# A change to a kernel

A Trainium2 kernel in raw Bass for eight cores. Each change is traced through the code before it is run; then its result is given, and at the end why.

## The inputs

From the reference program:

~~~python
D_MODEL = 2048
BATCH = 1
SEQ = 8192
DEPTH = 1
POOL_GROUPS = 4
POOL_WINDOWS = (2, 4, 8, 16)
POOL_GROUP_W = 192
POOL_W = POOL_GROUPS * POOL_GROUP_W
ATTN_HEADS = 6
HEAD_DIM = 128
ATTN_W = ATTN_HEADS * HEAD_DIM
IDX_HEADS = 4
IDX_DIM = 64
TOPK_MAX = 256
Q_BLOCK = 128
MEM_LEN = 256
XATTN_HEADS = 4
XATTN_W = XATTN_HEADS * HEAD_DIM
N_BRANCH = 3
N_GROUPS = 4
EXPERTS_PER_GROUP = 4
N_EXPERTS = N_GROUPS * EXPERTS_PER_GROUP
EXPERT_FF = 512
TOPK_EXPERT = 2
ROPE_THETA = 10000.0
NORM_EPS = 1e-6
IN_COLS = POOL_W + 3 * ATTN_W + IDX_HEADS * IDX_DIM + IDX_DIM + IDX_HEADS + XATTN_W + N_BRANCH * D_MODEL
def setup_inputs(seed: int = 0) -> dict:
    key = jax.random.key(seed)
    ks = jax.random.split(key, 24)
    f32 = jnp.float32
    L = DEPTH
    def nrm(k, shape, fan_in):
        return jax.random.normal(k, shape, f32) * (fan_in ** -0.5)
    def gain(k, shape):
        return 1.0 + 0.05 * jax.random.normal(k, shape, f32)
    return {
        "x": jax.random.normal(ks[0], (BATCH, SEQ, D_MODEL), f32),
        "mem": jax.random.normal(ks[1], (BATCH, MEM_LEN, D_MODEL), f32),
        "positions": jnp.broadcast_to(jnp.arange(SEQ, dtype=jnp.int32), (BATCH, SEQ)),
        "g_mix": gain(ks[2], (L, D_MODEL)),
        "w_in": nrm(ks[3], (L, D_MODEL, IN_COLS), D_MODEL),
        "b_gate": 0.02 * jax.random.normal(ks[4], (L, N_BRANCH * D_MODEL), f32),
        "w_pool_grp": nrm(ks[5], (L, POOL_GROUPS, POOL_GROUP_W, POOL_GROUP_W), POOL_GROUP_W),
        "pool_scale": gain(ks[6], (L, POOL_W)),
        "q_norm_g": gain(ks[7], (L, HEAD_DIM)),
        "k_norm_g": gain(ks[8], (L, HEAD_DIM)),
        "g_mem": gain(ks[9], (L, D_MODEL)),
        "w_mem_kv": nrm(ks[10], (L, D_MODEL, 2 * XATTN_W), D_MODEL),
        "xq_norm_g": gain(ks[11], (L, HEAD_DIM)),
        "xk_norm_g": gain(ks[12], (L, HEAD_DIM)),
        "w_pool_out": nrm(ks[13], (L, POOL_W, D_MODEL), POOL_W),
        "w_attn_out": nrm(ks[14], (L, ATTN_W, D_MODEL), ATTN_W),
        "w_cross_out": nrm(ks[15], (L, XATTN_W, D_MODEL), XATTN_W),
        "w_o": nrm(ks[16], (L, D_MODEL, D_MODEL), D_MODEL),
        "g_ffn": gain(ks[17], (L, D_MODEL)),
        "w_router_group": nrm(ks[18], (L, D_MODEL, N_GROUPS), D_MODEL),
        "w_router_expert": nrm(ks[19], (L, D_MODEL, N_EXPERTS), D_MODEL),
        "w_e_gate": nrm(ks[20], (L, N_EXPERTS, D_MODEL, EXPERT_FF), D_MODEL),
        "w_e_up": nrm(ks[21], (L, N_EXPERTS, D_MODEL, EXPERT_FF), D_MODEL),
        "w_e_down": nrm(ks[22], (L, N_EXPERTS, EXPERT_FF, D_MODEL), EXPERT_FF),
    }
~~~

## The kernel

This version passes the check below. Parts that the changes do not touch are left out, as marked.

~~~python
import numpy as np
from contextlib import ExitStack
import concourse.bass as bass
import concourse.mybir as mybir
from concourse.bass_utils import run_bass_kernel_spmd
F32 = mybir.dt.float32
BF16 = mybir.dt.bfloat16
I32 = mybir.dt.int32
U8 = mybir.dt.uint8
AF = mybir.ActivationFunctionType
ALU = mybir.AluOpType
AX = mybir.AxisListType
NCORES = 8
D = 2048
# ... lines 15 to 23 left out
VW = 132
# ... lines 25 to 27 left out
SCALE = float(128 ** -0.5)
GRP = 256
# ... lines 30 to 45 left out
def build(NS):
    S = 1024 * NS
    NT = S // 128
    NOWN = NS * 128
    NTOK = NOWN + 128
# ... lines 51 to 53 left out
    def din(name, shape, dt=F32):
        return nc.dram_tensor(name, list(shape), dt, kind="ExternalInput").ap()
# ... lines 56 to 63 left out
    mem = din("mem", [256, D])
# ... lines 65 to 91 left out
    KT_scr = nc.dram_tensor("KT_scr", [S // GRP, 128, 6 * GRP], BF16, kind="Internal").ap()
    V_scr = nc.dram_tensor("V_scr", [S // GRP, 128, 2 * 6 * VW], BF16, kind="Internal").ap()
# ... lines 94 to 96 left out
    hT_scr = nc.dram_tensor("hT_scr", [128, KC, NTOK], BF16, kind="Internal").ap()
    aT_scr = nc.dram_tensor("aT_scr", [128, 6, NOWN], BF16, kind="Internal").ap()
    W_scr = nc.dram_tensor("W_scr", [NE * 128, WROW], BF16, kind="Internal").ap()
    h2_scr = nc.dram_tensor("h2_scr", [NOWN, D], BF16, kind="Internal").ap()
    def sb(st, name, shape, dt=F32):
        return st.enter_context(nc.sbuf_tensor("s_" + name, list(shape), dt))
    def ps(st, name, shape, dt=F32):
        return st.enter_context(nc.psum_tensor("p_" + name, list(shape), dt))
    def sem(name):
        return es.enter_context(nc.semaphore(name))
    def kview(ap, p=128):
        return ap.rearrange("(k p) c -> p k c", p=p)
    SB_END = nc.sbuf_usable_end // 64 * 64
# ... lines 110 to 126 left out
        gp.dma_start(out=dst[q * rows:(q + 1) * rows, :], in_=src[q * rows:(q + 1) * rows, :]).then_inc(d_cast[n % 2], 16)
    identf = sb(es, "identf", [128, 128])
    identb = sb(es, "identb", [128, 128], BF16)
# ... lines 130 to 145 left out
    TC = 4
# ... lines 147 to 229 left out
        sp.dma_start(out=Gq[:, 0:128], in_=gq_d[:, :]).then_inc(d_cb, 16)
        sp.dma_start(out=Gk[:, 0:128], in_=gk_d[:, :]).then_inc(d_cb, 16)
        sp.dma_start(out=pos_i[:, 0:NS], in_=posT_own[:, :]).then_inc(d_cb, 16)
        sp.dma_start(out=pos_i[:, NS:NS + NT], in_=posT_all[:, :]).then_inc(d_cb, 16)
# ... lines 234 to 266 left out
    def b_pool(gp):
        gp.dma_start(out=WB[:], in_=w_b[:, :, :]).then_inc(d_wb_, 16)
# ... lines 269 to 275 left out
        def factors(c):
            own = c < NS // TC
            T = Town[:, c * TC:(c + 1) * TC, :] if own else Tch[c % 2][:]
# ... lines 279 to 290 left out
        def rotate(g):
            b, at = g % 2, 9 * g
            T = Town[:, g, :]
# ... lines 294 to 299 left out
            K = Qsb[b]
# ... lines 301 to 305 left out
            Q = qif[b]
# ... lines 307 to 409 left out
    def b_dve(dv):
# ... lines 411 to 416 left out
        def angles(c):
            at = 8 * c
            if c >= 1:
                dv.wait_ge(a_sin, c)
            pc = pos[:, c * TC:(c + 1) * TC].unsqueeze(2).to_broadcast([128, TC, 128])
# ... lines 422 to 481 left out
    def b_pe(pe):
# ... lines 483 to 505 left out
        def outs(g):
# ... lines 507 to 516 left out
            for h in range(4):
                m = pe.transpose(psQi[:, h * 128:(h + 1) * 128], qir[b][:, h, :, :].rearrange("p a d -> p (a d)"), identb[:])
# ... lines 519 to 533 left out
        block.sync(b_sp)
    stB.close()
# ... lines 536 to 561 stand in the diff
    kr = [sb(stC, "kr%d" % i, [128, 6, 128], BF16) for i in range(2)]
    kir = [sb(stC, "kir%d" % i, [128, 2, 64], BF16) for i in range(2)]
    KTst = [sb(stC, "KTst%d" % i, [128, 6, GRP], BF16) for i in range(2)]
    Vst = [sb(stC, "Vst%d" % i, [128, 2, 6, VW], BF16) for i in range(2)]
    zero = sb(stC, "zero", [128, 128], BF16)
    s_x = sb(stC, "s_x", [128, NT])
    s_xv = sb(stC, "s_xv", [128, 1])
    s_rs = sb(stC, "s_rs", [128, NT])
    s_k = sb(stC, "s_k", [128, NT, 6])
# ... lines 571 to 574 left out
    lo = sb(stC, "lo", [128, 1])
# ... lines 576 to 581 left out
    osb = sb(stC, "osb", [128, 6, VW])
    rden = sb(stC, "rden", [128, 6])
    attn_b = sb(stC, "attn_b", [128, 6, 128], BF16)
    aTst = sb(stC, "aTst", [128, 6, 128], BF16)
    psA = [ps(stC, "psA%d" % i, [128, 512]) for i in range(2)]
    psTr = ps(stC, "psTr", [128, 1024], BF16)
    psS = [ps(stC, "psS%d" % i, [128, 512]) for i in range(3)]
    psO = [ps(stC, "psO%d" % i, [128, 512]) for i in range(2)]
# ... lines 590 to 593 left out
    d_xT = [sem("d_xT%d" % i) for i in range(2)]
    d_tab = [sem("d_tab%d" % i) for i in range(2)]
# ... lines 596 to 602 stand in the diff
    a_x2 = sem("a_x2")
    t_mm = sem("t_mm")
# ... lines 605 to 607 left out
    g_kr = sem("g_kr")
    t_tr = sem("t_tr")
    a_tr = sem("a_tr")
    t_s = sem("t_s")
    a_s = sem("a_s")
    v_sc = sem("v_sc")
    v_th = sem("v_th")
    a_cn = sem("a_cn")
    v_mk = sem("v_mk")
    t_pv = sem("t_pv")
    a_ob = sem("a_ob")
    v_at = sem("v_at")
    a_aT = sem("a_aT")
    def w0s(s):
        return 8 * (s + 1) + LAG
    NSTEP = w0s(NS + 1)
    def window(n):
        return (n - w0s(0)) // 8 if n >= w0s(0) else -1
    def ix_units(n, cg):
# ... lines 627 to 629 left out
        k = 4 * (n - w0s(s)) + cg
        return range(min(2 * k, 2 * (s + 1)), min(2 * k + 2, 2 * (s + 1)))
    def at_units(n, cg):
        s = window(n) - 1
# ... lines 634 to 648 stand in the diff
            s = window(n)
            k = 4 * (n - w0s(s)) + cg
# ... lines 651 to 660 stand in the diff
            for g in ix_units(n, cg):
                for h in range(4):
                    ix_slot[ix0(s) + 4 * g + h] = n_s
                    n_s += 1
            for u in at_units(n, cg):
# ... lines 666 to 673 stand in the diff
            return range(0)
        return range(NITER * (w - first) // (8 - first), NITER * (w - first + 1) // (8 - first))
    def th_steps(s):
        return (12 if s else 10) + (5 if SHARE[s] else 4) * NITER
    def th0(s):
        return sum(th_steps(q) for q in range(s))
    def th_setup(s):
        return th_steps(s) - (5 if SHARE[s] else 4) * NITER
    def ac_sp(sp):
        def load_x(n):
            if n:
                sp.wait_ge(a_x2, 3 * (n - 1) + 1)
            sp.dma_start(out=xf[:], in_=x_all[n * 128:(n + 1) * 128, :]).then_inc(d_xf, 16)
        def load_tab(n):
            if n >= 2:
                sp.wait_ge(g_kr, 8 * (n - 2) + 8)
            sp.dma_start(out=tab[n % 2][:], in_=tab_scr[n]).then_inc(d_tab[n % 2], 16)
        def load_qi(s):
            if s >= 2:
                sp.wait_ge(t_s, ix_slot[ix0(s - 1) - 1] + 1)
            sp.dma_start(out=qiTs[s % 2][:].rearrange("p h t -> p (h t)"), in_=qiT_scr[s]).then_inc(d_qi[s % 2], 16)
        def load_q(s):
            if s >= 2:
# ... lines 697 to 710 stand in the diff
        load_x(1)
        load_x(2)
        begun = 0
        for n in range(NSTEP):
            s = window(n)
            if n + 3 < NT:
                load_x(n + 3)
            if 2 <= n + 1 < NT:
                load_tab(n + 1)
            if n in [w0s(q) - 2 for q in range(NS)]:
                load_qi((n + 2 - w0s(0)) // 8)
            if n in [w0s(q) + 2 for q in range(NS)]:
# ... lines 723 to 730 stand in the diff
                    sp.dma_start(out=aT_scr[:, :, (s - 2) * 128:(s - 1) * 128], in_=aTst[:]).then_inc(d_aT, 16)
# ... lines 732 to 738 stand in the diff
        sp.wait_ge(a_aT, NS)
        sp.dma_start(out=aT_scr[:, :, (NS - 1) * 128:NS * 128], in_=aTst[:]).then_inc(d_aT, 16)
        sp.wait_ge(d_aT, 16 * NS)
    def ac_pool(gp):
        def load_xT(n):
# ... lines 744 to 746 left out
        def rotate(n):
            b, at = n % 2, 8 * n
            T, K, Q = tab[b], Ksb[b], kif[b]
            gp.wait_ge(v_kn, n + 1)
            gp.wait_ge(d_tab[b], 16 * (n // 2 + 1))
            if n >= 1:
# ... lines 753 to 763 stand in the diff
            gp.tensor_tensor(out=ki2[:, 32:64], in0=Q[:, 0:32], in1=T[:, 352:384], op=ALU.mult).then_inc(g_kr, 1)
            gp.wait_ge(g_kr, at + 7)
            gp.tensor_tensor(out=kir[b][:], in0=ki1[:].unsqueeze(1).to_broadcast([128, 2, 64]), in1=ki2[:].unsqueeze(1).to_broadcast([128, 2, 64]),
                             op=ALU.add).then_inc(g_kr, 1)
        load_xT(0)
        load_xT(1)
        gp.dma_start(out=tmask[:], in_=tailmask_d[:, :]).then_inc(d_tm, 16)
        for i in range(2):
            gp.memset(Vst[i][:], 1.0).then_inc(p_v1, 1)
        for n in range(NT + 1):
            if 2 <= n + 1 < NT:
# ... lines 775 to 777 left out
            for i in range(CAST_C * n // NT, CAST_C * min(n + 1, NT) // NT):
                cast(gp, i)
        gp.wait_ge(t_mm, 4 * NT)
        for c0 in range(0, 1024, 512):
            gp.dma_start(out=Wkv[:, :, c0:c0 + 512], in_=wmkv_d[:, :, c0:c0 + 512]).then_inc(d_wkv, 16)
        gp.dma_start(out=Wxq, in_=w_xq[:, :, :]).then_inc(d_wxq, 16)
    def ac_act(ac):
# ... lines 785 to 804 left out
        def evict(n, cg):
# ... lines 806 to 809 left out
            if cg == 0:
                ac.wait_ge(a_x2, 3 * n + 3)
                if n >= 2:
                    ac.wait_ge(g_kr, 8 * (n - 2) + 8)
                ac.activation(out=Ksb[b][:, 0:3, :], in_=src[:, 0:384].rearrange("p (h d) -> p h d", h=3), func=AF.Copy, scale=rs).then_inc(a_ev, 1)
            if cg == 1:
                ac.activation(out=Ksb[b][:, 3:6, :], in_=src[:, 0:384].rearrange("p (h d) -> p h d", h=3), func=AF.Copy, scale=rs).then_inc(a_ev, 1)
            if cg == 2:
# ... lines 818 to 821 left out
                ac.activation(out=Vst[i][:, jj, 0:3, 0:128], in_=src[:, 0:384].rearrange("p (h d) -> p h d", h=3), func=AF.Copy, scale=rs).then_inc(a_ev, 1)
                ac.activation(out=kif[b][:], in_=src[:, 384:448], func=AF.Copy, scale=rs).then_inc(a_ev, 1)
            if cg == 3:
                ac.activation(out=Vst[i][:, jj, 3:6, 0:128], in_=src[:, 0:384].rearrange("p (h d) -> p h d", h=3), func=AF.Copy, scale=rs).then_inc(a_ev, 1)
        def keys_out(n):
            i, jj, half = (n // 2) % 2, n % 2, n // (NT // 2)
            ac.wait_ge(t_tr, k_tr[n] + 1)
            if n >= 4 and jj == 0:
                ac.wait_ge(d_KV[i], 32 * (n // 4))
            c0 = (n % (NT // 2)) * 128
# ... lines 832 to 847 stand in the diff
                ac.wait_ge(d_aT, 16 * s)
            ac.copy(aTst[:], psTr[:, 0:768].rearrange("p (h t) -> p h t", h=6)).then_inc(a_aT, 1)
        def relu(s, g):
            for h in range(4):
# ... lines 852 to 867 stand in the diff
                ac.wait_ge(v_at, 2 * s)
            for b in range(2):
                ac.copy(osb[:, 3 * b:3 * b + 3, :], psO[b][:, 0:3 * VW].rearrange("p (h c) -> p h c", h=3)).then_inc(a_ob, 1)
        def count(s, it):
            L, nA = 1024 * (s + 1), SHARE[s]
            ac.wait_ge(v_th, th0(s) + th_setup(s) + 5 * it + 1)
            ac.activation(out=ajunk[:, 0:nA], in_=sm[:, L - nA:L], func=AF.Sign, bias=mid[:, 0:1], scale=-1.0,
# ... lines 875 to 881 left out
        for n in range(NSTEP):
            s = window(n)
            for cg in range(4):
                k = 4 * (n - w0s(s)) + cg
                if n < NT:
                    evict(n, cg)
                if cg == 1 and 0 <= n - LAG < NT:
                    keys_out(n - LAG)
                if cg == 1 and n < NT:
                    head_squares(n)
                if cg == 2 and n < NT:
                    head_roots(n)
                if cg == 2 and n + 2 < NT:
                    squares(n + 2)
                if cg == 3 and n + 2 < NT:
                    root(n + 2)
                if cg == 3 and n < NT and n % 2 == 1:
# ... lines 899 to 907 stand in the diff
                    relu(s, g)
                for u in at_units(n, cg):
# ... lines 910 to 912 left out
            if 0 <= s < NS and SHARE[s]:
                for it in steps_of_passes(s, n - w0s(s)):
                    count(s, it)
        heads_out(NS - 1)
    def ac_dve(dv):
# ... lines 918 to 920 left out
        dv.memset(zero[:], 0.0).then_inc(v_c0, 1)
# ... lines 922 to 926 left out
        def scores(s, g):
            NG = 2 * (s + 1)
# ... lines 929 to 935 stand in the diff
                    dv.scalar_tensor_tensor(out=dst, in0=r_t[:], scalar=sgn[:, s, h:h + 1], in1=dst, op0=ALU.mult, op1=ALU.add).then_inc(v_sc, 1)
                    continue
                if g == 0 and s:
                    dv.wait_ge(v_mk, pc0(s))
                if g >= NG - 2:
# ... lines 941 to 943 left out
                    dv.scalar_tensor_tensor(out=dst, in0=r_t[:], scalar=sgn[:, s, 0:1], in1=tmask[:, tg * 512:(tg + 1) * 512],
                                            op0=ALU.mult, op1=ALU.add).then_inc(v_sc, 1)
                else:
                    dv.tensor_scalar(dst, r_t[:], sgn[:, s, 0:1], None, op0=ALU.mult).then_inc(v_sc, 1)
        def bounds(s):
            L = 1024 * (s + 1)
            t = th0(s)
            dv.wait_ge(v_sc, ix0(s + 1))
# ... lines 952 to 958 stand in the diff
                a = L - 1024 + 512 * q
                dv.wait_ge(v_th, t)
                dv.scalar_tensor_tensor(out=ttmp[:], in0=tmask[:, 512 * q:512 * (q + 1)], scalar=-2.0, in1=sm[:, a:a + 512], op0=ALU.mult, op1=ALU.add).then_inc(v_th, 1)
                dv.wait_ge(v_th, t + 1)
                dv.tensor_reduce(out=m1[:, q:q + 1], in_=ttmp[:], axis=AX.X, op=ALU.min).then_inc(v_th, 1)
                t += 2
            dv.wait_ge(v_th, t)
            dv.tensor_tensor(out=lo[:], in0=m1[:, 0:1], in1=m1[:, 1:2], op=ALU.min).then_inc(v_th, 1)
            t += 1
            if s:
                dv.tensor_reduce(out=m1[:, 2:3], in_=sm[:, 0:L - 1024], axis=AX.X, op=ALU.min).then_inc(v_th, 1)
                dv.wait_ge(v_th, t + 1)
                dv.tensor_tensor(out=lo[:], in0=lo[:], in1=m1[:, 2:3], op=ALU.min).then_inc(v_th, 1)
                t += 2
            dv.wait_ge(v_th, t)
            dv.tensor_tensor(out=w0[:], in0=hi0[:], in1=lo[:], op=ALU.subtract).then_inc(v_th, 1)
            dv.wait_ge(v_th, t + 1)
            dv.tensor_scalar(w0[:], w0[:], 1.001, 1e-6, op0=ALU.mult, op1=ALU.add).then_inc(v_th, 1)
            dv.memset(cnt[:], 0.0).then_inc(v_th, 1)
            dv.memset(csum[:], 0.0).then_inc(v_th, 1)
        def search(s, it):
            L, nA = 1024 * (s + 1), SHARE[s]
            sc = 2.0 ** -(it + 1)
            t = th0(s) + th_setup(s) + (5 if nA else 4) * it
            dv.wait_ge(v_th, t)
            dv.tensor_scalar(mid[:], w0[:], sc, lo[:, 0:1], op0=ALU.mult, op1=ALU.add).then_inc(v_th, 1)
            dv.wait_ge(v_th, t + 1)
            dv.tensor_scalar(cjunk[:, 0:L - nA], sm[:, 0:L - nA], mid[:, 0:1], None, op0=ALU.is_ge, op1=ALU.add,
                             accum_out=cnt[:, it:it + 1]).then_inc(v_th, 1)
            dv.wait_ge(v_th, t + 2)
            total, least = cnt[:, it:it + 1], 255.5
            t += 2
            if nA:
                dv.wait_ge(a_cn, sum(NITER for q in range(s) if SHARE[q]) + it + 1)
                dv.scalar_tensor_tensor(out=csum[:], in0=cntA[:, it:it + 1], scalar=-0.5, in1=total, op0=ALU.mult, op1=ALU.add).then_inc(v_th, 1)
                dv.wait_ge(v_th, t + 1)
                total, least = csum[:], 255.5 - nA / 2
                t += 1
            dv.scalar_tensor_tensor(out=gew[:], in0=total, scalar=least, in1=w0[:], op0=ALU.is_ge, op1=ALU.mult).then_inc(v_th, 1)
            dv.wait_ge(v_th, t + 1)
            dv.scalar_tensor_tensor(out=lo[:], in0=gew[:], scalar=sc, in1=lo[:], op0=ALU.mult, op1=ALU.add).then_inc(v_th, 1)
# ... lines 1000 to 1009 stand in the diff
                dv.wait_ge(v_at, 2 * s)
            dv.reciprocal(rden[:], osb[:, :, 128]).then_inc(v_at, 1)
            dv.wait_ge(v_at, 2 * s + 1)
            if s:
                dv.wait_ge(t_tr, fin_tr[s - 1] + 1)
            dv.tensor_tensor(out=attn_b[:], in0=osb[:, :, 0:128], in1=rden[:].unsqueeze(2).to_broadcast([128, 6, 128]),
                             op=ALU.mult).then_inc(v_at, 1)
        for n in range(NSTEP):
            s = window(n)
            w = n - w0s(s)
            if 1 <= n <= NT:
# ... lines 1021 to 1034 left out
    def ac_pe(pe):
        def project(n, cg):
# ... lines 1037 to 1041 left out
                pe.wait_ge(a_ev, 5 * n - 1 + cg)
            for kc in range(KC):
                m = pe.matmul(psA[cg % 2][:, 0:w], lhsT=xT[n % 2][:, kc, :], rhs=WA[:, kc, c0:c0 + w], start=(kc == 0), stop=(kc == KC - 1))
# ... lines 1045 to 1051 stand in the diff
        def keys(n):
            b = n % 2
            bank_free(k_tr[n])
            pe.wait_ge(g_kr, 8 * n + 8)
# ... lines 1056 to 1068 stand in the diff
            for h in range(6):
                m = pe.transpose(psTr[:, h * 128:(h + 1) * 128], attn_b[:, h, :], identb[:])
            m.then_inc(t_tr, 1)
        def index(s, g):
# ... lines 1073 to 1079 stand in the diff
                    pe.wait_ge(a_s, j - 2)
                pe.matmul(psS[j % 3][:, :], lhsT=qiTs[s % 2][64 * half:64 * half + 64, h, :], rhs=kiT[64 * half:64 * half + 64, g2 * 512:(g2 + 1) * 512],
# ... lines 1082 to 1119 stand in the diff
            s = window(n)
            for cg in range(4):
                k = 4 * (n - w0s(s)) + cg
                if n < NT:
# ... lines 1124 to 1132 stand in the diff
                    index(s, g)
                for u in at_units(n, cg):
                    logits(s - 1, u)
# ... lines 1136 to 1143 stand in the diff
        block.scalar(ac_act)
        block.vector(ac_dve)
        block.gpsimd(ac_pool)
# ... lines 1147 to 1150 left out
    hT = sb(stD, "hT", [128, KC, NTOK], BF16)
    attnT = sb(stD, "attnT2", [128, 6, NOWN], BF16)
# ... lines 1153 to 1158 left out
    mt = [sb(stX, "mt%d" % i, [128, D]) for i in range(2)]
# ... lines 1160 to 1181 left out
    d_hTs = sem("d_hTs")
    d_aTs = sem("d_aTs")
    d_xc = sem("d_xc")
    d_mt = [sem("d_mt%d" % i) for i in range(2)]
# ... lines 1186 to 1198 left out
    t_xl = sem("t_xl")
    a_xp = sem("a_xp")
    t_xo = sem("t_xo")
# ... lines 1202 to 1218 stand in the diff
        def heads(u):
            ac.wait_ge(a_kraw, u + 1)
# ... lines 1221 to 1224 left out
            ac.activation(out=xssq[:], in_=xssq[:], func=AF.Ln, bias=EPS, scale=1.0 / 128).then_inc(a_xsq, 1)
            ac.wait_ge(a_xsq, 3 * u + 2)
            ac.activation(out=xfac[:], in_=xssq[:], func=AF.Exp, scale=-0.5).then_inc(a_xsq, 1)
        for m in range(2):
            ac.wait_ge(v_xs0, m + 1)
            ac.wait_ge(d_mt[m], 16)
            if m:
                ac.wait_ge(a_xs, 3)
            ac.activation(out=xqT[:].rearrange("p h t -> p (h t)")[:, 0:D], in_=mt[m][:], func=AF.Square, accum_out=xs_ss[m][:]).then_inc(a_xs, 1)
            ac.wait_ge(a_xs, 3 * m + 1)
            ac.activation(out=xs_sd[m][:], in_=xs_ss[m][:], func=AF.Ln, bias=EPS, scale=1.0 / D).then_inc(a_xs, 1)
            ac.wait_ge(a_xs, 3 * m + 2)
            ac.activation(out=xs_rs[m][:], in_=xs_sd[m][:], func=AF.Exp, scale=-0.5).then_inc(a_xs, 1)
            for half in range(2):
                ac.wait_ge(t_mT2, 2 * m + half + 1)
                ac.copy(memT[:, half * 8:(half + 1) * 8, m * 128:(m + 1) * 128],
# ... lines 1241 to 1379 left out
    U = [sb(stP, "U%d" % i, [96, NS, 144]) for i in range(2)]
# ... lines 1381 to 1397 left out
        sp.dma_start(out=pscale[:], in_=pscale_d[:, :]).then_inc(d_pc, 16)
        sp.dma_start(out=invcnt[:], in_=invcnt_d[:, :, :]).then_inc(d_pc, 16)
    def merge_weights(gp, j):
        wb = j % 2
        gp.dma_start(out=Wg_[wb].rearrange("p k b c -> p (k b c)"), in_=w_g[j]).then_inc(d_wg[wb], 16)
        gp.dma_start(out=Wpo_[wb].rearrange("p k c -> p (k c)"), in_=wpo_d[j]).then_inc(d_wbr[wb], 16)
        gp.dma_start(out=Wao_[wb].rearrange("p k c -> p (k c)"), in_=wao_d[j]).then_inc(d_wbr[wb], 16)
        gp.dma_start(out=Wco_[wb].rearrange("p k c -> p (k c)"), in_=wco_d[j]).then_inc(d_wbr[wb], 16)
    def p_pool(gp):
        gp.dma_start(out=Wpg[:], in_=wpg_d.rearrange("g (i p) o -> p g i o", p=96)).then_inc(d_wpg, 16)
# ... lines 1408 to 1434 left out
    def p_dve(dv):
        dv.wait_ge(p_u0, 4)
        dv.wait_ge(d_pc, 32)
        for cc in range(8):
# ... lines 1439 to 1441 left out
            cur, d, k, at = u_t, 1, 0, pl0(cc)
# ... lines 1443 to 1503 left out
        gp.dma_start(out=Wo[q][:].rearrange("p k c -> p (k c)"), in_=wo_d[q]).then_inc(d_wo[q], 16)
# ... lines 1505 to 1515 left out
        sp.dma_start(out=bgT[:], in_=bgT_d[:, :]).then_inc(d_bg, 16)
# ... lines 1517 to 1626 left out
        sp.dma_start(out=Wb[n][:, 0:WGU], in_=W_scr[r0:r0 + 128, 0:WGU]).then_inc(done, 16)
        sp.dma_start(out=Wb[n][:, WGU:WROW], in_=W_scr[r0:r0 + 128, WGU:WROW]).then_inc(done, 16)
# ... lines 1629 to 1631 left out
        sp.dma_start(out=gffn[:], in_=gffn_d[:, :]).then_inc(d_oc, 16)
        sp.dma_start(out=wr[:], in_=kview(wr_d)).then_inc(d_oc, 16)
# ... lines 1634 to 1776 left out
    r_t = [sb(stF, "r_t%d" % c, [128, NS, 4]) for c in range(2)]
# ... lines 1778 to 1854 left out
        sp.dma_start(out=rcon[:], in_=rcon_d[:, :]).then_inc(d_rc, 16)
# ... lines 1856 to 1914 left out
        ac.activation(out=r_ex[:], in_=r_eg[:], func=AF.Exp).then_inc(a_q, 1)
        ac.wait_ge(v_q, 21)
        ac.activation(out=r_ed[:], in_=r_dm[:], func=AF.Exp).then_inc(a_q, 1)
# ... lines 1918 to 1935 left out
    def f_dve(dv):
# ... lines 1937 to 1948 left out
        dv.tensor_reduce(out=r_mg[:], in_=lgG, axis=AX.X, op=ALU.max).then_inc(v_q, 1)
        dv.wait_ge(v_q, 1)
        dv.tensor_tensor(out=r_eg[:], in0=lgG, in1=rep(r_mg[:], 4), op=ALU.subtract).then_inc(v_q, 1)
# ... lines 1952 to 1954 left out
        dv.tensor_tensor(out=r_tg[:], in0=r_tg[:], in1=con(RC_IO, 4), op=ALU.add).then_inc(v_q, 1)
        dv.wait_ge(v_q, 4)
        dv.tensor_reduce(out=r_gi[:], in_=r_tg[:], axis=AX.X, op=ALU.min).then_inc(v_q, 1)
        dv.wait_ge(v_q, 5)
        dv.tensor_tensor(out=r_ohg[:], in0=con(RC_IO, 4), in1=rep(r_gi[:], 4), op=ALU.is_equal).then_inc(v_q, 1)
        dv.wait_ge(v_q, 6)
        dv.tensor_tensor(out=r_prod[:], in0=lgE, in1=r_ohg[:].unsqueeze(3).to_broadcast([128, NS, 4, 4]), op=ALU.mult).then_inc(v_q, 1)
        dv.wait_ge(v_q, 7)
        dv.tensor_reduce(out=r_les[:], in_=r_prod[:].rearrange("p s g j -> p s j g"), axis=AX.X, op=ALU.add).then_inc(v_q, 1)
        at = 8
# ... lines 1965 to 1982 left out
        dv.tensor_tensor(out=r_dm[:], in0=r_m[1][:], in1=r_m[0][:], op=ALU.subtract).then_inc(v_q, 1)
        dv.wait_ge(v_q, 20)
        dv.tensor_tensor(out=r_M[:].rearrange("p c s e -> p (c s) e"), in0=con(RC_E16, 16, 2 * NS),
                         in1=flat(r_ec[:]).unsqueeze(2).to_broadcast([128, 2 * NS, 16]), op=ALU.is_equal).then_inc(v_q, 1)
        dv.wait_ge(v_q, 22)
        dv.tensor_tensor(out=r_Mb[:, 0:NS, :], in0=r_M[:, 0, :, :], in1=r_M[:, 1, :, :], op=ALU.add).then_inc(v_q, 1)
        dv.wait_ge(a_q, 2)
        dv.tensor_scalar(r_den[:], r_ed[:], 1.0, None, op0=ALU.add).then_inc(v_q, 1)
        dv.tensor_reduce(out=r_sg[:], in_=r_ex[:], axis=AX.X, op=ALU.add).then_inc(v_q, 1)
# ... lines 1992 to 1995 left out
        dv.tensor_tensor(out=r_w[:, 0, :], in0=r_wa[:], in1=r_pg[:], op=ALU.mult).then_inc(v_q, 1)
        dv.wait_ge(v_q, 28)
        dv.tensor_tensor(out=r_w[:, 1, :], in0=r_w[:, 0, :], in1=r_ed[:], op=ALU.mult).then_inc(v_q, 1)
# ... lines 1999 to 2001 left out
        dv.tensor_tensor(out=r_c6[:], in0=r_rk[:, NS, :].unsqueeze(2).to_broadcast([128, 16, NTH]), in1=con(RC_TH, NTH, 16), op=ALU.is_ge)
        dv.tensor_tensor(out=r_pr[:], in0=r_M[:], in1=r_rk[:, 0:NS, :].unsqueeze(1).to_broadcast([128, 2, NS, 16]), op=ALU.mult).then_inc(v_q, 1)
        dv.wait_ge(v_q, 31)
        dv.tensor_reduce(out=r_cE[:], in_=r_c6[:], axis=AX.X, op=ALU.add)
        dv.tensor_reduce(out=r_r[:], in_=r_pr[:].rearrange("p c s e -> p (c s) e"), axis=AX.X, op=ALU.add).then_inc(v_q, 1)
        dv.wait_ge(v_q, 32)
        dv.tensor_tensor(out=r_bs2[:], in0=r_cE[:].unsqueeze(1).to_broadcast([128, 16, 16]),
                         in1=rcon[:, RC_LT:RC_LT + 256].rearrange("p (e f) -> p e f", e=16), op=ALU.mult)
        dv.tensor_tensor(out=r_q7[:], in0=r_r[:].unsqueeze(2).to_broadcast([128, 2 * NS, 7]), in1=con(RC_Q, 7, 2 * NS), op=ALU.is_ge).then_inc(v_q, 1)
        dv.wait_ge(v_q, 33)
        dv.tensor_reduce(out=r_bs[:], in_=r_bs2[:], axis=AX.X, op=ALU.add)
        dv.tensor_reduce(out=r_q[:], in_=r_q7[:], axis=AX.X, op=ALU.add).then_inc(v_q, 1)
        dv.wait_ge(v_q, 34)
        dv.tensor_tensor(out=r_B[:], in0=r_bs[:], in1=rcon[:, RC_B:RC_B + 16], op=ALU.add)
        dv.tensor_tensor(out=r_in[:], in0=r_bs[:], in1=r_cE[:], op=ALU.add)
        dv.scalar_tensor_tensor(out=r_h1[:], in0=flat(r_ec[:]), scalar=float(NST), in1=r_q[:], op0=ALU.mult, op1=ALU.add)
        dv.scalar_tensor_tensor(out=r_lo[:], in0=r_q[:], scalar=-128.0, in1=r_r[:], op0=ALU.mult, op1=ALU.add).then_inc(v_q, 1)
        dv.wait_ge(v_q, 35)
        dv.tensor_tensor(out=r_pB[:], in0=r_M[:], in1=r_B[:].unsqueeze(1).unsqueeze(1).to_broadcast([128, 2, NS, 16]), op=ALU.mult)
# ... lines 2021 to 2139 left out
def _prep_inputs(inp, NS):
    f32 = np.float32
    S = 1024 * NS
    NT = S // 128
# ... lines 2144 to 2150 left out
    hp = np.float32(np.pi / 2)
# ... lines 2152 to 2216 left out
def run(inp, NS):
# ... lines 2218 to 2222 left out
    S = 1024 * NS
# ... lines 2224 to 2232 left out
~~~

## The check

Each version is built for the chip and then run in the instruction-level simulator with its race detector on. The run must end, and the outputs must be finite and agree with the reference within bounds. A version can fail by a data race, a semaphore race, a deadlock, NaN or inf, wrong values, a read of memory that it has not written, or a refusal by the build. The simulator fills memory that was never written with NaN and refuses most reads of bytes that still belong to an earlier tile.

## Change 1, to the kernel above

~~~diff
--- before.py
+++ after.py
@@ -536,26 +536,25 @@
     nc.clear_and_free_semaphores(sems_b)
     nc.all_engine_barrier()
     stC = ExitStack()
+    NKV = 4
     kiT = sb(stC, "kiT", [128, S // 2], BF16)
     qTs = [sb(stC, "qTs%d" % i, [128, 6, 128], BF16) for i in range(2)]
     qiTs = [sb(stC, "qiTs%d" % i, [128, 4, 128], BF16) for i in range(2)]
     sm = sb(stC, "sm", [128, S])
-    cjunk = nc.alloc_sbuf_tensor_at("s_cjunk", [128, 7168], U8, offset=SB_END - 7168)
-    mb = [nc.alloc_sbuf_tensor_at("s_mb%d" % i, [128, 1024], BF16, offset=SB_END - 7168 + 2048 * i) for i in range(2)]
-    ttmp = nc.alloc_sbuf_tensor_at("s_ttmp", [128, 512], F32, offset=SB_END - 7168 + 4096)
+    rh = [nc.alloc_sbuf_tensor_at("s_rh%d" % i, [128, 512], F32, offset=SB_END - 8192 + 2048 * i) for i in range(4)]
+    cjunk = nc.alloc_sbuf_tensor_at("s_cjunk", [128, 7168], U8, offset=SB_END - 8192)
+    ttmp = nc.alloc_sbuf_tensor_at("s_ttmp", [128, 512], F32, offset=SB_END - 8192)
     ajunk = sb(stC, "ajunk", [128, 2560], U8)
     tmask = sb(stC, "tmask", [128, 1024], BF16)
-    rh = [sb(stC, "rh%d" % i, [128, 512]) for i in range(3)]
-    maskT = sb(stC, "maskT", [128, S // 128, 128], BF16)
-    KTp = [sb(stC, "KTp%d" % i, [128, 6, GRP], BF16) for i in range(3)]
-    Vp = [sb(stC, "Vp%d" % i, [128, 2, 6, VW], BF16) for i in range(3)]
-    pT_ = [sb(stC, "pT%d" % i, [128, 2, 2, 128], BF16) for i in range(3)]
+    mb = sb(stC, "mb", [128, S], BF16)
+    KTp = [sb(stC, "KTp%d" % i, [128, 6, GRP], BF16) for i in range(NKV)]
+    Vp = [sb(stC, "Vp%d" % i, [128, 2, 6, VW], BF16) for i in range(NKV)]
+    pT_ = [sb(stC, "pT%d" % i, [128, 3, 128], BF16) for i in range(3)]
     xf = sb(stC, "xf", [128, D])
     xT = [sb(stC, "xT%d" % i, [128, KC, 128], BF16) for i in range(2)]
     tab = [sb(stC, "tab%d" % i, [128, TABW]) for i in range(2)]
     Ksb = [sb(stC, "Ksb%d" % i, [128, 6, 128]) for i in range(2)]
     kif = [sb(stC, "kif%d" % i, [128, 64]) for i in range(2)]
-    k1 = sb(stC, "k1", [128, 6, 128])
     k2 = sb(stC, "k2", [128, 6, 128])
     ki1 = sb(stC, "ki1", [128, 64])
     ki2 = sb(stC, "ki2", [128, 64])
@@ -596,7 +595,7 @@
     d_qs = [sem("d_qs%d" % i) for i in range(2)]
     d_qi = [sem("d_qi%d" % i) for i in range(2)]
     d_KV = [sem("d_KV%d" % i) for i in range(2)]
-    d_kv = [sem("d_kv%d" % i) for i in range(3)]
+    d_kv = [sem("d_kv%d" % i) for i in range(NKV)]
     d_aT = sem("d_aT")
     p_v1 = sem("p_v1")
     v_c0 = sem("v_c0")
@@ -634,15 +633,15 @@
         if not 0 <= s < NS:
             return range(0)
         k = 4 * (n - w0s(s + 1)) + cg
-        U = 12 * (s + 1)
-        return range(U * max(k - 2, 0) // 30, U * max(k - 1, 0) // 30)
+        U = 16 * (s + 1)
+        return range(U * max(k - 1, 0) // 31, U * k // 31)
     def ix0(s):
         return sum(8 * (q + 1) for q in range(s))
     def at0(s):
-        return sum(12 * (q + 1) for q in range(s))
+        return sum(16 * (q + 1) for q in range(s))
     def pc0(s):
         return sum(q + 1 for q in range(s))
-    ix_slot, at_slot, k_tr, mk_tr, fin_tr = {}, {}, {}, {}, {}
+    ix_slot, at_slot, k_tr, fin_tr = {}, {}, {}, {}
     n_s = n_tr = 0
     for n in range(NSTEP):
         for cg in range(4):
@@ -651,10 +650,6 @@
             if cg == 1 and 0 <= n - LAG < NT:
                 k_tr[n - LAG] = n_tr
                 n_tr += 1
-            if k == 0 and 1 <= s <= NS:
-                for pc in range(s):
-                    mk_tr[pc0(s - 1) + pc] = n_tr
-                    n_tr += 1
             if k == 2 and s >= 2:
                 fin_tr[s - 2] = n_tr
                 n_tr += 1
@@ -666,8 +661,6 @@
                 at_slot[at0(s - 1) + u] = n_s
                 n_s += 1
     fin_tr[NS - 1] = n_tr
-    def copied(i):
-        return len([q for q in list(k_tr.values()) + list(mk_tr.values()) if q <= i])
     def steps_of_passes(s, w):
         first = (2 * (s + 1) + 7) // 8
         if w < first:
@@ -697,14 +690,14 @@
                 sp.wait_ge(t_s, at_slot[at0(s - 1) - 1] + 1)
             sp.dma_start(out=qTs[s % 2][:].rearrange("p h t -> p (h t)"), in_=qT_scr[s]).then_inc(d_qs[s % 2], 16)
         def load_group(s, j):
-            i = at0(s) // 3 + j
+            i = at0(s) // 4 + j
             if j == 0:
                 for b in range(2):
                     sp.wait_ge(d_KV[b], 32 * 2 * (s + 1))
-            if i >= 3:
-                sp.wait_ge(t_pv, 3 * (i - 3) + 3)
-            sp.dma_start(out=KTp[i % 3][:].rearrange("p h t -> p (h t)"), in_=KT_scr[j]).then_inc(d_kv[i % 3], 16)
-            sp.dma_start(out=Vp[i % 3][:].rearrange("p t h c -> p (t h c)"), in_=V_scr[j]).then_inc(d_kv[i % 3], 16)
+            if i >= NKV:
+                sp.wait_ge(t_pv, 4 * (i - NKV) + 4)
+            sp.dma_start(out=KTp[i % NKV][:].rearrange("p h t -> p (h t)"), in_=KT_scr[j]).then_inc(d_kv[i % NKV], 16)
+            sp.dma_start(out=Vp[i % NKV][:].rearrange("p t h c -> p (t h c)"), in_=V_scr[j]).then_inc(d_kv[i % NKV], 16)
         load_x(0)
         load_tab(0)
         load_tab(1)
@@ -723,8 +716,8 @@
                 load_q(s)
             if s >= 1:
                 if n == w0s(s):
-                    begun = 3
-                    for j in range(3):
+                    begun = NKV
+                    for j in range(NKV):
                         load_group(s - 1, j)
                 if n == w0s(s) + 1 and s >= 2:
                     sp.wait_ge(a_aT, s - 1)
@@ -732,7 +725,7 @@
                 for cg in range(4):
                     us = at_units(n, cg)
                     if len(us):
-                        upto = min(us[-1] // 3 + 2, 4 * s - 1)
+                        upto = min(us[-1] // 4 + NKV - 1, 4 * s - 1)
                         for j in range(begun, upto + 1):
                             load_group(s - 1, j)
                         begun = max(begun, upto + 1)
@@ -753,11 +746,12 @@
                 gp.wait_ge(g_kr, at)
             if n >= 2:
                 gp.wait_ge(t_tr, k_tr[n - 2] + 1)
-            gp.tensor_tensor(out=k1[:], in0=K[:], in1=T[:, 0:128].unsqueeze(1).to_broadcast([128, 6, 128]), op=ALU.mult).then_inc(g_kr, 1)
             gp.tensor_tensor(out=k2[:, :, 0:64], in0=K[:, :, 64:128], in1=T[:, 128:192].unsqueeze(1).to_broadcast([128, 6, 64]), op=ALU.mult).then_inc(g_kr, 1)
             gp.tensor_tensor(out=k2[:, :, 64:128], in0=K[:, :, 0:64], in1=T[:, 192:256].unsqueeze(1).to_broadcast([128, 6, 64]), op=ALU.mult).then_inc(g_kr, 1)
+            gp.wait_ge(g_kr, at + 2)
+            gp.tensor_tensor(out=K[:], in0=K[:], in1=T[:, 0:128].unsqueeze(1).to_broadcast([128, 6, 128]), op=ALU.mult).then_inc(g_kr, 1)
             gp.wait_ge(g_kr, at + 3)
-            gp.tensor_tensor(out=kr[b][:], in0=k1[:], in1=k2[:], op=ALU.add).then_inc(g_kr, 1)
+            gp.tensor_tensor(out=kr[b][:], in0=K[:], in1=k2[:], op=ALU.add).then_inc(g_kr, 1)
             gp.wait_ge(a_ev, 5 * n + 5)
             gp.tensor_tensor(out=ki1[:], in0=Q[:], in1=T[:, 256:320], op=ALU.mult).then_inc(g_kr, 1)
             gp.tensor_tensor(out=ki2[:, 0:32], in0=Q[:, 32:64], in1=T[:, 320:352], op=ALU.mult).then_inc(g_kr, 1)
@@ -832,16 +826,11 @@
             ac.copy(kiT[64 * half:64 * half + 64, c0:c0 + 128], psTr[64 * half:64 * half + 64, 768:896])
             ac.copy(KTst[i][:, :, jj * 128:(jj + 1) * 128], psTr[:, 0:768].rearrange("p (h t) -> p h t", h=6)).then_inc(a_tr, 1)
         def store_keys(j):
-            ac.wait_ge(a_tr, copied(k_tr[2 * j + 1]))
+            ac.wait_ge(a_tr, 2 * j + 2)
             ac.dma_start(out=KT_scr[j], in_=KTst[j % 2][:].rearrange("p h t -> p (h t)")).then_inc(d_KV[j % 2], 16)
         def store_values(j):
             ac.wait_ge(a_ev, 5 * (2 * j + 1) + 5)
             ac.dma_start(out=V_scr[j], in_=Vst[j % 2][:].rearrange("p t h c -> p (t h c)")).then_inc(d_KV[j % 2], 16)
-        def mask_out(s, pc):
-            ac.wait_ge(t_tr, mk_tr[pc0(s) + pc] + 1)
-            if s and pc == 0:
-                ac.wait_ge(t_s, at_slot[at0(s) - 1] + 1)
-            ac.copy(maskT[:, pc * 8:(pc + 1) * 8, :].rearrange("p c t -> p (c t)"), psTr[:, :]).then_inc(a_tr, 1)
         def heads_out(s):
             ac.wait_ge(t_tr, fin_tr[s] + 1)
             if s:
@@ -852,16 +841,18 @@
                 i = ix0(s) + 4 * g + h
                 j = ix_slot[i]
                 ac.wait_ge(t_s, j + 1)
-                if i >= 3:
-                    ac.wait_ge(v_sc, i - 2)
-                ac.activation(out=rh[i % 3][:], in_=psS[j % 3][:, :], func=AF.Relu).then_inc(a_s, 1)
+                if g == 0 and h == 0 and s:
+                    ac.wait_ge(v_th, th0(s))
+                if i >= 4:
+                    ac.wait_ge(v_sc, i - 3)
+                ac.activation(out=rh[i % 4][:], in_=psS[j % 3][:, :], func=AF.Relu).then_inc(a_s, 1)
         def exp(s, u):
             i = at0(s) + u
             j = at_slot[i]
             ac.wait_ge(t_s, j + 1)
             if i >= 3:
                 ac.wait_ge(t_pv, i - 2)
-            ac.activation(out=pT_[i % 3][:].rearrange("p a c t -> p (a c t)"), in_=psS[j % 3][:, :], func=AF.Exp, scale=SCALE).then_inc(a_s, 1)
+            ac.activation(out=pT_[i % 3][:].rearrange("p h t -> p (h t)"), in_=psS[j % 3][:, 0:384], func=AF.Exp, scale=SCALE).then_inc(a_s, 1)
         def sums_out(s):
             ac.wait_ge(t_pv, at0(s + 1))
             if s:
@@ -899,9 +890,6 @@
                     store_values(n // 2)
                 if cg == 1 and 0 <= n - LAG < NT and (n - LAG) % 2 == 1:
                     store_keys((n - LAG) // 2)
-                if k == 0 and 1 <= s <= NS:
-                    for pc in range(s):
-                        mask_out(s - 1, pc)
                 if k == 2 and s >= 2:
                     heads_out(s - 2)
                 for g in ix_units(n, cg):
@@ -929,7 +917,7 @@
             dst = sm[:, g * 512:(g + 1) * 512]
             for h in range(4):
                 i = ix0(s) + 4 * g + h
-                r_t = rh[i % 3]
+                r_t = rh[i % 4]
                 dv.wait_ge(a_s, ix_slot[i] + 1)
                 if h:
                     dv.wait_ge(v_sc, i)
@@ -952,7 +940,6 @@
             if s:
                 dv.wait_ge(v_mk, pc0(s))
                 dv.wait_ge(v_th, t)
-                dv.wait_ge(t_tr, mk_tr[pc0(s) - 1] + 1)
             dv.tensor_reduce(out=hi0[:], in_=sm[:, 0:L], axis=AX.X, op=ALU.max).then_inc(v_th, 1)
             t += 1
             for q in range(2):
@@ -1000,10 +987,9 @@
         def masks(s):
             dv.wait_ge(v_th, th0(s + 1))
             for pc in range(s + 1):
-                i = pc0(s) + pc
-                if i >= 2:
-                    dv.wait_ge(t_tr, mk_tr[i - 2] + 1)
-                dv.tensor_scalar(mb[i % 2][:], sm[:, pc * 1024:(pc + 1) * 1024], lo[:, 0:1], -30000.0, op0=ALU.is_lt, op1=ALU.mult).then_inc(v_mk, 1)
+                if pc < s:
+                    dv.wait_ge(t_s, at_slot[at0(s - 1) + 16 * pc + 15] + 1)
+                dv.tensor_scalar(mb[:, pc * 1024:(pc + 1) * 1024], sm[:, pc * 1024:(pc + 1) * 1024], lo[:, 0:1], -30000.0, op0=ALU.is_lt, op1=ALU.mult).then_inc(v_mk, 1)
         def finalize(s):
             dv.wait_ge(a_ob, 2 * (s + 1))
             if s:
@@ -1045,7 +1031,7 @@
             m.then_inc(t_mm, 1)
         def bank_free(i):
             if i:
-                pe.wait_ge(a_tr, copied(i - 1))
+                pe.wait_ge(a_tr, len([q for q in k_tr.values() if q < i]))
                 done = len([q for q in fin_tr.values() if q < i])
                 if done:
                     pe.wait_ge(a_aT, done)
@@ -1056,13 +1042,6 @@
             for h in range(6):
                 pe.transpose(psTr[:, h * 128:(h + 1) * 128], kr[b][:, h, :], identb[:])
             pe.transpose(psTr[:, 768:896], kir[b][:].rearrange("p a d -> p (a d)"), identb[:]).then_inc(t_tr, 1)
-        def mask(s, pc):
-            i = pc0(s) + pc
-            bank_free(mk_tr[i])
-            pe.wait_ge(v_mk, i + 1)
-            for c in range(8):
-                m = pe.transpose(psTr[:, c * 128:(c + 1) * 128], mb[i % 2][:, c * 128:(c + 1) * 128], identb[:])
-            m.then_inc(t_tr, 1)
         def heads(s):
             bank_free(fin_tr[s])
             pe.wait_ge(v_at, 2 * s + 2)
@@ -1073,7 +1052,7 @@
             half, g2 = g // 8, g % 8
             if g == 0:
                 pe.wait_ge(d_qi[s % 2], 16 * (s // 2 + 1))
-                pe.wait_ge(a_tr, copied(k_tr[8 * s + 7]))
+                pe.wait_ge(a_tr, 8 * s + 8)
             for h in range(4):
                 j = ix_slot[ix0(s) + 4 * g + h]
                 if j >= 3:
@@ -1082,38 +1061,36 @@
                           start=True, stop=True).then_inc(t_s, 1)
         def logits(s, u):
             i = at0(s) + u
-            g, hp = u // 3, u % 3
-            j, kv = at_slot[i], i // 3
+            t, hh = u // 2, 3 * (u % 2)
+            j, kv = at_slot[i], i // 4
+            if u % 16 == 0:
+                pe.wait_ge(v_mk, pc0(s) + u // 16 + 1)
             if u == 0:
-                pe.wait_ge(a_tr, copied(mk_tr[pc0(s + 1) - 1]))
                 pe.wait_ge(d_qs[s % 2], 16 * (s // 2 + 1))
                 if s:
                     pe.wait_ge(a_ob, 2 * s)
-                pe.wait_ge(d_kv[kv % 3], 32 * (kv // 3 + 1))
+                pe.wait_ge(d_kv[kv % NKV], 32 * (kv // NKV + 1))
                 for b in range(2):
-                    pe.matmul(psO[b][:, 0:3 * VW], lhsT=zero[:], rhs=Vp[kv % 3][:, 0, 0:3, :].rearrange("p h c -> p (h c)"),
+                    pe.matmul(psO[b][:, 0:3 * VW], lhsT=zero[:], rhs=Vp[kv % NKV][:, 0, 0:3, :].rearrange("p h c -> p (h c)"),
                               start=True, stop=False, skip_group_check=True)
-            if hp == 0:
-                pe.wait_ge(d_kv[kv % 3], 32 * (kv // 3 + 1))
+            if u % 4 == 0:
+                pe.wait_ge(d_kv[kv % NKV], 32 * (kv // NKV + 1))
             if j >= 3:
                 pe.wait_ge(a_s, j - 2)
             pS = psS[j % 3]
-            pe.matmul(pS[:, :], lhsT=identb[:], rhs=maskT[:, 2 * g:2 * g + 2, :].rearrange("p c t -> p (c t)").unsqueeze(1).to_broadcast([128, 2, 256]),
+            pe.matmul(pS[:, 0:384], lhsT=mb[:, t * 128:(t + 1) * 128], rhs=identb[:].unsqueeze(1).to_broadcast([128, 3, 128]),
                       start=True, stop=False, skip_group_check=True)
-            for a in range(2):
-                for c in range(2):
-                    m = pe.matmul(pS[:, (2 * a + c) * 128:(2 * a + c + 1) * 128], lhsT=KTp[kv % 3][:, 2 * hp + a, c * 128:(c + 1) * 128],
-                                  rhs=qTs[s % 2][:, 2 * hp + a, :], start=False, stop=(a == 1 and c == 1), skip_group_check=True)
+            for a in range(3):
+                m = pe.matmul(pS[:, a * 128:(a + 1) * 128], lhsT=KTp[kv % NKV][:, hh + a, (t % 2) * 128:(t % 2 + 1) * 128],
+                              rhs=qTs[s % 2][:, hh + a, :], start=False, stop=(a == 2), skip_group_check=True)
             m.then_inc(t_s, 1)
         def values(s, u):
             i = at0(s) + u
-            kv, hp = i // 3, u % 3
+            kv, t, b = i // 4, u // 2, u % 2
             pe.wait_ge(a_s, at_slot[i] + 1)
-            for a in range(2):
-                h = 2 * hp + a
-                for c in range(2):
-                    m = pe.matmul(psO[h // 3][:, (h % 3) * VW:(h % 3 + 1) * VW], lhsT=pT_[i % 3][:, a, c, :], rhs=Vp[kv % 3][:, c, h, :],
-                                  start=False, stop=(u == 12 * (s + 1) - 1), skip_group_check=True)
+            for a in range(3):
+                m = pe.matmul(psO[b][:, a * VW:(a + 1) * VW], lhsT=pT_[i % 3][:, a, :], rhs=Vp[kv % NKV][:, t % 2, 3 * b + a, :],
+                              start=False, stop=(u >= 16 * (s + 1) - 2), skip_group_check=True)
             m.then_inc(t_pv, 1)
         pe.wait_ge(v_c0, 4)
         for n in range(NSTEP):
@@ -1124,9 +1101,6 @@
                     project(n, cg)
                 if cg == 1 and 0 <= n - LAG < NT:
                     keys(n - LAG)
-                if k == 0 and 1 <= s <= NS:
-                    for pc in range(s):
-                        mask(s - 1, pc)
                 if k == 2 and s >= 2:
                     heads(s - 2)
                 for g in ix_units(n, cg):
@@ -1136,8 +1110,8 @@
                     if u >= 2:
                         values(s - 1, u - 2)
                 if k == 31 and s >= 1:
-                    values(s - 1, 12 * s - 2)
-                    values(s - 1, 12 * s - 1)
+                    values(s - 1, 16 * s - 2)
+                    values(s - 1, 16 * s - 1)
         heads(NS - 1)
     with nc.Block() as block:
         block.tensor(ac_pe)
@@ -1202,17 +1176,18 @@
     a_xo = sem("a_xo")
     v_xd = sem("v_xd")
     def x_sp(sp):
-        sp.dma_start(out=hT[:], in_=hT_scr[:, :, :]).then_inc(d_hTs, 16)
-        sp.dma_start(out=attnT[:], in_=aT_scr[:, :, :]).then_inc(d_aTs, 16)
+        for m in range(2):
+            sp.dma_start(out=mt[m][:], in_=mem[m * 128:(m + 1) * 128, :]).then_inc(d_mt[m], 16)
         sp.dma_start(out=gmem[:], in_=gmem_d[:, :]).then_inc(d_xc, 16)
         sp.dma_start(out=gxq[:], in_=gxq_d[:, :]).then_inc(d_xc, 16)
         sp.dma_start(out=gxk[:], in_=gxk_d[:, :]).then_inc(d_xc, 16)
-        for m in range(2):
-            sp.dma_start(out=mt[m][:], in_=mem[m * 128:(m + 1) * 128, :]).then_inc(d_mt[m], 16)
+        sp.dma_start(out=hT[:], in_=hT_scr[:, :, :]).then_inc(d_hTs, 16)
+        sp.dma_start(out=attnT[:], in_=aT_scr[:, :, :]).then_inc(d_aTs, 16)
         sp.wait_ge(d_aTs, 16)
     def x_pool(gp):
         gp.dma_start(out=Wup[:], in_=w_up[:, :, :]).then_inc(d_wup, 16)
         gp.memset(vm[:], 1.0).then_inc(p_vm, 1)
+        gp.wait_ge(d_hTs, 16)
         for n in range(CAST_C, CAST_X):
             cast(gp, n)
     def x_act(ac):
~~~

### Trace

1. Hunks in order.
   - Buffers: `rh` becomes four slots at SB_END-8192. `cjunk` and `ttmp` move to SB_END-8192. `mb` becomes [128, S] in the stack. `maskT` and `k1` go. `KTp`/`Vp` get NKV=4 slots, and `pT_` is [128,3,128].
   - `d_kv`: four semaphores.
   - `at_units`, `at0`: 16 units per 1024 keys, spread over k=1..31. `mk_tr` and `copied` go.
   - `load_group`: four units per group, ring of four.
   - `rotate`: first product now in place in `K`.
   - ACT: `mask_out` goes; `relu` gets a `v_th` wait and i%4; `exp` covers 384 columns.
   - DVE: `scores` uses i%4, `bounds` loses a `t_tr` wait, `masks` waits on `t_s`.
   - PE: `bank_free`, `index`, `logits` and `values` rewritten; `mask` goes.
   - Cross phase: SP load order, and a `d_hTs` wait on Pool.

2. Space per partition. Stack: -6144 (`rh`), -16384 (`maskT`), +16384 (`mb`, S=8192), +3072 (`KTp`), +3168 (`Vp`), -768 (`pT_`), -3072 (`k1`) = -3744. The top region grows by 1024, so the net is -2720 and the gap widens. The home of `WA`, `Wkv` and `Wxq` is in left-out lines, so nothing is concluded about it.

3. Aliasing of `rh`, `cjunk`, `ttmp`. `cjunk` covers bytes 0..7167 of the 8192, which is all or part of every `rh` slot; `ttmp` is `rh[0]`.
   - Can `ttmp` or `cjunk` overwrite an unread `rh`? `bounds` opens with `dv.wait_ge(v_sc, ix0(s + 1))`, so every score of s has been read.
   - Can `relu(s)` overwrite a live `cjunk`? At g=0, h=0 ACT waits `v_th >= th0(s)`. Setup is 1+4+1+1+1+2=10, plus 2 when s>0, giving 12. A search pass is mid, count, (csum), gew, lo, giving 4 or 5. So th0(s) is exactly the end of search s-1, and later relus follow on the same ACT queue.
   - Slot reuse: i=4 waits `v_sc >= 1`, which is score 0 read; the last index 287 waits 284, which is score 283. This matches i-4.
   - Could the new wait deadlock? Where `SHARE[s - 1]` is nonzero, search s-1 needs ACT's `count`, issued at the end of iterations in window s-1. `steps_of_passes` ends at NITER for w=7, and `relu(s,0)` is at k=0 of the next window. No cycle.

4. Removed waits. The `bounds` wait on `mk_tr` protected `mb` under `cjunk`; `mb` is now its own tensor. `mask_out` waited on `t_s` to protect `maskT`; that duty passes to `masks`, in step 5. `logits` waited for `maskT`; it now waits `v_mk >= pc0(s) + u // 16 + 1` at every u%16==0.

5. `mb` write after read. A 1024-key chunk is 8 tiles times 2 units = 16 units. `masks(s)` for pc<s waits `at_slot[at0(s-1)+16*pc+15]+1`, the last unit of that chunk in attention s-1. For s=1, pc=0: at0(0)+15 = 15, the last of 16 units. For s=7, pc=6: 111 of 0..111 relative. Chunk pc=s had no earlier reader. `t_s` sits on the unit's last matmul, and the Trainium skill's TensorE page states that MATMULs complete in program order, so the mask matmul has read `mb` by then.
   - Does DVE stall PE in a cycle? The call site is left out. PE at k=31 of window s needs ACT's evictions and exps, and no relu remains there (index units end by k=s). Formerly, for s>=2, the third chunk waited on a mask transpose that PE issued only at k=0 of window s+1, a later point than the new wait. For s=1 the new wait ends with attention 0 inside window 1. No printed line on that path needs DVE work queued behind `masks`.

6. Unit numbering. U=16: k=1 gives range(0,0), k=2 gives range(0,1), k=31 gives range(15,16). U=128: k=1 gives 0..3, k=31 gives 123..127. Every unit appears once. PE, ACT and the slot builder all run ix then at. `values` lags by two and its last two follow at k=31, numbers 16s-2 and 16s-1.
   - Units at k=1 now precede `heads` at k=2. `logits` u=0 waits `a_ob >= 2*s`, so `psO` has been copied out; `heads` uses `psTr`. Independent.

7. Logits arithmetic. `lhsT=mb[:, t*128..]` is [query, key] and `rhs` is the identity three times, so the output is [key, (head, query)] holding the mask. `start=True` clears the bank's bits and sets columns 0..383; the three key products accumulate there in 128-column slices. `hh`=0 or 3 covers heads 0-2 and 3-5. `exp` reads exactly `[:, 0:384]`, so columns 384..511 are not needed. `values` adds head 3b+a at a*132 of `psO[b]`, 396 columns at most, matching `sums_out`. The stop flag covers the last unit of each bank. `psS` reuse waits `a_s >= j-2`, which is slot j-3 read.

8. KV ring. Attention s starts at group at0(s)/4; each group is 256 keys = 2 tiles = 4 units. Group i>=4 waits `t_pv >= 4*(i-4)+4`, all units of the group it replaces. The first NKV loads for s=1 are groups 0..3, exactly 4*s.
   - Could SP block PE? With G=us[-1]//4, loading G+3 needs unit 4G-1 retired. That happens at logits 4G+1, in group G, already loaded; at the next step PE needs x loaded three ahead and a `tab` already requested. At the end the cap `4*s-1` holds. `d_kv` rises by 32 per load, and PE waits `32*(kv//4+1)`. No two loads share a semaphore while in flight.

9. `rotate`. Increments 1 and 2 are the `k2` halves, reading `K`; `gp.wait_ge(g_kr, at + 2)` then allows the in-place product (3), and at+3 allows the add (4). The total stays 8. ACT refills that slot after `g_kr >= 8*(n-2)+8`, and `v_kn` precedes Pool's write. The cross-core hazard does not arise, since partitions line up and waits stand anyway.

10. Transpose bookkeeping. `t_tr` counts keys and heads; `a_tr` counts keys only. `store_keys` needs keys 0..2j+1 = 2j+2; `index` needs 8s+8. `bank_free` counts earlier keys on `a_tr` and earlier heads on `a_aT`, so `psTr` is never written while ACT reads it.

11. Cross phase. Loads of `mt`, the gains, `hT` and `attnT` keep their semaphores and totals. Pool's wait on `d_hTs` is met by an SP DMA with no wait before it.

12. Weighing. No fault was found on the printed lines. The riskiest new access is `relu` writing `rh` over `cjunk`/`ttmp`, closed by `ac.wait_ge(v_th, th0(s))`; next is `mb` rewritten under attention s-1, closed by the `t_s` wait. The residue is the left-out `masks` call site and the placement of fixed-address tensors. The forecast is that the version passes.

Verdict before the run: it passes the check (chance of passing: 84 in 100).

### Result

The version deadlocked.

~~~text
DeadlockException: Deadlock detected!
simulate(): machine quiescent with 5 timeline(s) still parked — deadlock:
  Core 0: PE waits for SP, SP waits for ACT, ACT waits for PE.
  Core 0: PE is stuck at I-4332 (EventSemaphore, just before kernel.py:1074): d_kv0 (Sem121) is 32 and must be >= 64. SP I-21835 (DMACopy, kernel.py:699) would add 16, but comes 7 instructions after I-21828, where SP is stuck; 69 more instructions would add to it.
  Core 0: SP is stuck at I-21828 (EventSemaphore, just before kernel.py:679): a_x2 (Sem128) is 84 and must be >= 85. ACT I-14240 (Activation, kernel.py:781) would add 1, but comes 13 instructions after I-14227, where ACT is stuck; 107 more instructions would add to it.
  Core 0: ACT is stuck at I-14227 (EventSemaphore, just before kernel.py:855): t_s (Sem136) is 56 and must be >= 57. PE I-4340 (Matmult, kernel.py:1084) would add 1, but comes 8 instructions after I-4332, where PE is stuck; 807 more instructions would add to it.
  Core 0: PL is stuck at I-20983 (EventSemaphore, just before kernel.py:739): t_mm (Sem129) is 106 and must be >= 108. PE I-4357 (Matmult, kernel.py:1030) would add 1, but comes 25 instructions after I-4332, where PE is stuck; 149 more instructions would add to it.
  Core 0: DVE is stuck at I-18564 (EventSemaphore, just before kernel.py:932): a_s (Sem137) is 56 and must be >= 58. ACT I-14229 (Activation, kernel.py:855) would add 1, but comes 2 instructions after I-14227, where ACT is stuck; 807 more instructions would add to it.
~~~

## Trying a fix

PE, SP and ACT wait in a ring. PE's `d_kv0` >= 64 is 32 * (4 // 4 + 1), group 4, the first of attention 1. SP is stuck in `load_x(29)`, since 3 * 28 + 1 = 85, at n = 26, before it issues that window's first `load_group` calls. The missing `a_x2` increment likely comes from `squares(28)`, which ACT runs at cg 2 of n = 26. ACT's `t_s` >= 57 is the `exp` of slot 56 (24 + 16 + 16 slots precede it) at cg 1. The change's `range(U * max(k - 1, 0) // 31, U * k // 31)` gives unit 0 at k = 1 once U >= 32; U = 16 escapes. The first unit must follow `squares`. Restoring the old offset does this for every window, on PE, ACT and SP alike, and keeps 16 units per 1024 keys.

~~~diff
--- before.py
+++ after.py
@@ -635,5 +635,5 @@
         k = 4 * (n - w0s(s + 1)) + cg
         U = 16 * (s + 1)
-        return range(U * max(k - 1, 0) // 31, U * k // 31)
+        return range(U * max(k - 2, 0) // 30, U * max(k - 1, 0) // 30)
     def ix0(s):
         return sum(8 * (q + 1) for q in range(s))
~~~

No unit precedes k = 2, where ACT issues `squares(n + 2)` ahead of `exp`, so SP can pass `load_x` and load the groups. At k = 31 the range still ends at U. The steepest rate is 128 / 30: cg 0 and cg 1 together hold at most 9 units, at most three groups beyond the last one, which `NKV - 1` covers. No buffer changes. The remaining risk is the left-out `masks` call site and whatever the deadlock hid. Chance of passing: 85 in 100.

The patched version passed the check.

The pass confirms that starting the units no earlier than k=2 breaks the ring; that `squares` holds the awaited increment stays a reading of left-out lines, and the patched version was not run on a chip. It cures the fault and gives up the spread over k=1..31. "The first unit must follow `squares`" holds only while `load_x(n + 3)` stays ahead of the window's first `load_group` calls; issuing those loads ahead of `load_x(n + 3)` is another place to mend.

## Why change 1 failed

A load must not queue behind a wait whose increment comes only after the wait for that same load is met. Before the change, `U * max(k - 1, 0) // 30` put the first unit at k=2 or later, and ACT queues `squares` before that step's `exp`. The queue orders are fixed in the code, and the Trainium skill's page on debugging hangs names an unsatisfiable set of semaphore waits as a cause, so a chip would hang too (not run).

The trace in hindsight. Step 8 went wrong. Its question "Could SP block PE?" followed only the `t_pv` wait of the ring and closed with "at the next step PE needs x loaded three ahead and a `tab` already requested". That says PE does not yet need the new x. It assumed that SP reaches the group loads freely, without asking what `load_x` itself waits for.

Step 6 held the other half: it tabulated U=128 at k=1 as 0..3 and saw that "Units at k=1 now precede `heads` at k=2", but checked that move only against `psO` and `psTr`.

The printed lines were enough, once `squares` (its body is left out) is read, from its name and its place before `root`, as the first of the three `a_x2` increments for a tile: `sp.wait_ge(a_x2, 3 * (n - 1) + 1)`, called at the top of the n loop before `load_group`; `if cg == 2 and n + 2 < NT:` with `squares(n + 2)` on ACT; and 32*1//31 = 1. Step 12's finding of no fault falls with this.

The patched version changes only the formula of `at_units`.

To carry over. When a schedule formula moves work earlier in a step, rerun the loop for each size at its first non-empty k, and check on every feeding queue that no wait ahead of the needed load depends, directly or through another engine, on something that is issued only after the consumers' wait for that load.
